# Output-projection weights split ahead of time, and DMA issue spread over the Sync, Scalar and GpSimd queues

A Trainium2 kernel in Tile, reviewed for correctness before it was run.

## The reference

~~~python
import math
import jax, jax.numpy as jnp
from jax import lax
import numpy as np
D_MODEL = 1024
BATCH = 1
SEQ = 2048
DEPTH = 1
PLE_DIM = 256
D_MIX_SSD = D_MODEL
D_MIX_CONV = D_MODEL
D_MIX = D_MIX_SSD + D_MIX_CONV
SSD_HEAD_DIM = 64
SSD_HEADS = D_MIX_SSD // SSD_HEAD_DIM
SSD_GROUPS = 2
HEADS_PER_GROUP = SSD_HEADS // SSD_GROUPS
D_STATE = 64
SSD_CONV_W = 4
CHUNK = 128
SSD_CONV_DIM = D_MIX_SSD + 2 * SSD_GROUPS * D_STATE
SC_CONV_W = 3
IN_SPLITS = [SSD_CONV_DIM, SSD_HEADS, D_MIX_SSD, D_MIX_CONV, D_MIX_CONV, D_MIX_CONV, D_MIX_CONV]
IN_COLS = sum(IN_SPLITS)
EPS = 1e-6
kernel_name = "hybrid_ssd_shortconv_parallel_heads"
def rmsnorm(x, w):
    xf = x.astype(jnp.float32)
    xf = xf * lax.rsqrt(jnp.mean(xf * xf, axis=-1, keepdims=True) + EPS)
    return (xf * w.astype(jnp.float32)).astype(x.dtype)
def causal_dwconv(u, w, b=None):
    k_w = w.shape[0]
    length = u.shape[1]
    up = jnp.pad(u, ((0, 0), (k_w - 1, 0), (0, 0)))
    y = up[:, 0:length] * w[0]
    for k in range(1, k_w):
        y = y + up[:, k:k + length] * w[k]
    if b is not None:
        y = y + b
    return y
def segsum(a):
    t = a.shape[-1]
    cs = jnp.cumsum(a, axis=-1)
    diff = cs[..., :, None] - cs[..., None, :]
    mask = jnp.tril(jnp.ones((t, t), dtype=bool))
    return jnp.where(mask, diff, -jnp.inf)
def ssd_chunked(x, dt, a, b_mat, c_mat, d_skip):
    bsz, length, _, _ = x.shape
    nc = length // CHUNK
    g, r, p, n = SSD_GROUPS, HEADS_PER_GROUP, SSD_HEAD_DIM, D_STATE
    xd = (x * dt[..., None]).reshape(bsz, nc, CHUNK, g, r, p)
    bc = b_mat.reshape(bsz, nc, CHUNK, g, n)
    cc = c_mat.reshape(bsz, nc, CHUNK, g, n)
    adt = (dt * a).reshape(bsz, nc, CHUNK, g, r).transpose(0, 3, 4, 1, 2)
    a_cs = jnp.cumsum(adt, axis=-1)
    decay_in = jnp.exp(segsum(adt))
    cb = jnp.einsum("bclgn,bcsgn->bgcls", cc, bc)
    y_diag = jnp.einsum("bgrcls,bcsgrp->bclgrp", cb[:, :, None] * decay_in, xd)
    decay_states = jnp.exp(a_cs[..., -1:] - a_cs).transpose(0, 3, 4, 1, 2)
    states = jnp.einsum("bclgn,bclgrp->bcgrpn", bc, xd * decay_states[..., None])
    init = jnp.zeros_like(states[:, :1])
    states = jnp.concatenate([init, states], axis=1)
    totals = jnp.pad(a_cs[..., -1], ((0, 0), (0, 0), (0, 0), (1, 0)))
    decay_chunk = jnp.exp(segsum(totals))
    new_states = jnp.einsum("bgrzc,bcgrpn->bzgrpn", decay_chunk, states)
    prev_states = new_states[:, :-1]
    decay_out = jnp.exp(a_cs).transpose(0, 3, 4, 1, 2)
    y_off = jnp.einsum("bclgn,bcgrpn->bclgrp", cc, prev_states) * decay_out[..., None]
    y = (y_diag + y_off).reshape(bsz, length, SSD_HEADS, p)
    return y + d_skip[:, None] * x
def hybrid_layer(x, p_i, norm_pre, norm_post, w_in, ssd_conv_w, ssd_conv_b, dt_bias,
                 a_log, d_skip, ssd_norm, sc_conv_w, w_out, w_ple_gate, w_ple_proj):
    bsz, length, _ = x.shape
    h = rmsnorm(x, norm_pre)
    proj = h @ w_in
    idx = list(np.cumsum(IN_SPLITS)[:-1])
    xbc, dt_raw, z_ssd, sc_h, sc_b, sc_c, z_sc = jnp.split(proj, idx, axis=-1)
    xbc = jax.nn.silu(causal_dwconv(xbc, ssd_conv_w, ssd_conv_b))
    xs, bm, cm = jnp.split(xbc, [D_MIX_SSD, D_MIX_SSD + SSD_GROUPS * D_STATE], axis=-1)
    xs = xs.reshape(bsz, length, SSD_HEADS, SSD_HEAD_DIM)
    bm = bm.reshape(bsz, length, SSD_GROUPS, D_STATE)
    cm = cm.reshape(bsz, length, SSD_GROUPS, D_STATE)
    dt = jax.nn.softplus(dt_raw + dt_bias)
    a = -jnp.exp(a_log)
    y_ssd = ssd_chunked(xs, dt, a, bm, cm, d_skip).reshape(bsz, length, D_MIX_SSD)
    yz = (y_ssd * jax.nn.silu(z_ssd)).reshape(bsz, length, SSD_GROUPS, D_MIX_SSD // SSD_GROUPS)
    y_ssd = rmsnorm(yz, ssd_norm.reshape(SSD_GROUPS, -1)).reshape(bsz, length, D_MIX_SSD)
    v = causal_dwconv(sc_c * sc_h, sc_conv_w)
    y_sc = sc_b * v * jax.nn.silu(z_sc)
    mix = jnp.concatenate([y_ssd, y_sc], axis=-1) @ w_out
    x = x + rmsnorm(mix, norm_post)
    gate = jax.nn.sigmoid(x @ w_ple_gate)
    return x + gate * (p_i @ w_ple_proj)
def setup_inputs(seed: int = 0) -> dict:
    key = jax.random.key(seed)
    ks = jax.random.split(key, 16)
    f32 = jnp.float32
    x = jax.random.normal(ks[0], (BATCH, SEQ, D_MODEL), f32)
    p = jax.random.normal(ks[1], (DEPTH, BATCH, SEQ, PLE_DIM), f32)
    norm_pre = 1.0 + 0.05 * jax.random.normal(ks[2], (DEPTH, D_MODEL), f32)
    norm_post = 1.0 + 0.05 * jax.random.normal(ks[3], (DEPTH, D_MODEL), f32)
    w_in = jax.random.normal(ks[4], (DEPTH, D_MODEL, IN_COLS), f32) * D_MODEL ** -0.5
    ssd_conv_w = jax.random.normal(ks[5], (DEPTH, SSD_CONV_W, SSD_CONV_DIM), f32) * SSD_CONV_W ** -0.5
    ssd_conv_b = 0.02 * jax.random.normal(ks[6], (DEPTH, SSD_CONV_DIM), f32)
    dt0 = jnp.exp(jax.random.uniform(ks[7], (DEPTH, SSD_HEADS), f32,
                                     math.log(1e-3), math.log(1e-1)))
    dt_bias = dt0 + jnp.log(-jnp.expm1(-dt0))
    a_log = jnp.log(jax.random.uniform(ks[8], (DEPTH, SSD_HEADS), f32, 1.0, 16.0))
    d_skip = 1.0 + 0.05 * jax.random.normal(ks[9], (DEPTH, SSD_HEADS), f32)
    ssd_norm = 1.0 + 0.05 * jax.random.normal(ks[10], (DEPTH, D_MIX_SSD), f32)
    sc_conv_w = jax.random.normal(ks[11], (DEPTH, SC_CONV_W, D_MIX_CONV), f32) * SC_CONV_W ** -0.5
    w_out = jax.random.normal(ks[12], (DEPTH, D_MIX, D_MODEL), f32) * D_MIX ** -0.5
    w_ple_gate = jax.random.normal(ks[13], (DEPTH, D_MODEL, D_MODEL), f32) * D_MODEL ** -0.5
    w_ple_proj = jax.random.normal(ks[14], (DEPTH, PLE_DIM, D_MODEL), f32) * (0.5 * PLE_DIM ** -0.5)
    return {"x": x, "p": p, "norm_pre": norm_pre, "norm_post": norm_post, "w_in": w_in,
            "ssd_conv_w": ssd_conv_w, "ssd_conv_b": ssd_conv_b, "dt_bias": dt_bias,
            "a_log": a_log, "d_skip": d_skip, "ssd_norm": ssd_norm, "sc_conv_w": sc_conv_w,
            "w_out": w_out, "w_ple_gate": w_ple_gate, "w_ple_proj": w_ple_proj}
def reference(x, p, norm_pre, norm_post, w_in, ssd_conv_w, ssd_conv_b, dt_bias, a_log,
              d_skip, ssd_norm, sc_conv_w, w_out, w_ple_gate, w_ple_proj):
    for i in range(DEPTH):
        x = hybrid_layer(x, p[i], norm_pre[i], norm_post[i], w_in[i], ssd_conv_w[i],
                         ssd_conv_b[i], dt_bias[i], a_log[i], d_skip[i], ssd_norm[i],
                         sc_conv_w[i], w_out[i], w_ple_gate[i], w_ple_proj[i])
    return x
_drawn_inputs = setup_inputs
def setup_inputs(seed=0):
    import zlib
    import numpy as np
    out = dict(_drawn_inputs(seed))
    spreads = {}
    factors = {'ssd_conv_b': 3.442}
    for name, (base, spread) in spreads.items():
        noise = np.random.default_rng([zlib.crc32(name.encode()), seed]).standard_normal(out[name].shape)
        drawn = base * np.exp(spread * noise) if base else spread * noise
        out[name] = __import__('jax').numpy.asarray(drawn.astype(out[name].dtype))
    for name, factor in factors.items():
        out[name] = (out[name] * factor).astype(out[name].dtype)
    return out
~~~

## The kernel before

This version passed the check below.

Parts that the change does not touch are left out, as marked.

~~~python
from contextlib import ExitStack
import concourse.bass as bass
import concourse.tile as tile
from concourse import mybir
from concourse._compat import with_exitstack
F32 = mybir.dt.float32
F32R = mybir.dt.float32r
AF = mybir.ActivationFunctionType
ALU = mybir.AluOpType
PSUM = bass.MemoryType.PSUM
DRAM = bass.MemoryType.DRAM
NOSYNC = mybir.DependencyInfo(mybir.DependencyClass.NoSync, mybir.DependencyReason.DATA)
P = 128
D = 1024
T = 2048
KD = D // P
KM = 2 * KD
TB = 1024
NB = T // TB
TG = 512
NG = T // TG
NH = 16
CH = 128
NCH = TB // CH
EPS = 1e-6
T_C, T_B, T_XS, T_Z, T_H, T_GB, T_GC, T_ZS = 0, 1, 2, 10, 18, 26, 34, 42
NT = 50
C_CW, C_CB, C_SW, C_PRE, C_POST, C_SN, C_DS = 0, 40, 50, 74, 82, 90, 98
C_DTB, C_AL = 106, 122
NCOL = 138
K_ID, K_TRI, K_SUF, K_I16 = 0, 128, 256, 384
NCST = 400
ORDER = (1, 5, 6, 3, 7, 2, 4)
ORDER0 = (1, 2, 5, 6, 3, 7, 4)
BANK = {1: "X", 6: "X", 7: "X", 4: "X", 5: "Z", 3: "Z", 2: "Y"}
OPENS = (1, 5, 2)
FIRST = ORDER[:4]
GORDER = (1, 2, 6, 5, 3, 7, 4)
GATES = ([(p, n) for p in (1, 2, 6) for n in range(4)]
# ... lines 40 to 42 left out
def hybrid_kernel(ctx: ExitStack, tc: tile.TileContext, xT, pT, w_t, w_dt, w_o, w_g, w_p, cols_d, cst_d, outT):
    nc = tc.nc
    V, S, G, TE = nc.vector, nc.scalar, nc.gpsimd, nc.tensor
    const = ctx.enter_context(tc.tile_pool(name="const", bufs=1))
    pw = ctx.enter_context(tc.tile_pool(name="pw", bufs=6))
    pact = ctx.enter_context(tc.tile_pool(name="pact", bufs=4))
    praw = ctx.enter_context(tc.tile_pool(name="praw", bufs=9))
    dram = ctx.enter_context(tc.tile_pool(name="dram", bufs=1, space=DRAM))
    yz_d = [dram.tile([KD, P, TB], F32, name=f"yz_d{b}") for b in range(NB)]
    t_d = {b: dram.tile([7, 4, P, TG], F32, name=f"t_d{b}") for b in range(1, NB)}
    xs_d = [dram.tile([KD, P, TB], F32, name=f"xs_d{b}") for b in range(NB)]
    gz_d = [dram.tile([KD, P, TB], F32, name=f"gz_d{b}") for b in range(NB)]
    cb_d = [dram.tile([2, P, TB], F32, name=f"cb_d{b}") for b in range(NB)]
    part_d = [dram.tile([KD, P, TG], F32, name=f"part_d{g}") for g in range(NG)]
    ysc_d = [dram.tile([KD, P, TB], F32, name=f"ysc_d{b}") for b in range(NB)]
    ple_d = [dram.tile([KD, P, TB], F32, name=f"ple_d{b}") for b in range(NB)]
    grs_d = [dram.tile([2, TB], F32, name=f"grs_d{b}") for b in range(NB)]
    rs_d = [dram.tile([1, TB], F32, name=f"rs_d{b}") for b in range(NB)]
    rs2_d = [dram.tile([1, TG], F32, name=f"rs2_d{g}") for g in range(NG)]
    acs_d = [dram.tile([NH, TB], F32, name=f"acs_d{b}") for b in range(NB)]
    so_d = [dram.tile([2, P, 2, TG], F32, name=f"so_d{d}") for d in range(KD)]
    sg_d = [dram.tile([7, P, 2, TG], F32, name=f"sg_d{n}") for n in range(KD // 2)]
    cols = const.tile([P, NCOL], F32, name="cols")
    epsc = const.tile([P, 2], F32, name="epsc")
    G.memset(epsc[:, 0:1], EPS)
    G.memset(epsc[:, 1:2], 4.0 * EPS)
    ones_d = const.tile([P, P], F32, name="ones_d")
    G.memset(ones_d, 1.0 / D)
    cst = const.tile([P, NCST], F32, name="cst")
# ... lines 72 to 75 left out
    nea = const.tile([P, NH], F32, name="nea")
    ds2 = const.tile([P, KD], F32, name="ds2")
    halo_x = const.tile([P, 10, 3], F32, name="halo_x")
    halo_s = const.tile([P, KD, 2], F32, name="halo_s")
    sm = lambda n: [const.tile([P, NH, NCH], F32, name=f"{n}_{b}") for b in range(NB)]
# ... lines 81 to 86 left out
    class Weights:
        SLOTS = 6
        def __init__(self, seq):
            self.seq, self.n, self.ready = seq, 0, []
        def fill(self, n):
            while self.n < len(self.seq) and len(self.ready) < n:
                name, fill = self.seq[self.n]
                sp = pw.tile([P, 2, 4, P], F32R, tag="wsp", name=f"ws_{name}", bufs=self.SLOTS)
# ... lines 95 to 100 left out
    def load_w(src, name, pool):
        kn, cn = src.shape[1:]
        raw = pool.tile([P, 4, P], F32, tag="wraw", name=f"wr_{name}")
        nc.sync.dma_start(raw[:, :kn, :cn], src)
        return raw
    def split_w(sp, raw, kn=4):
        S.copy(sp[:, 0, :kn, :], raw[:, :kn, :])
        V.tensor_tensor(sp[:, 1, :kn, :], raw[:, :kn, :], sp[:, 0, :kn, :].bitcast(F32), ALU.subtract)
    def direct(src, name, pool):
        return name, lambda sp: split_w(sp, load_w(src, name, pool), src.shape[1])
    def stored(src, name):
        return name, lambda sp: nc.sync.dma_start(sp.bitcast(F32).rearrange("p a k c -> p a (k c)"), src)
    def split_dt(halves, name, pool):
        def fill(sp):
            raws = [load_w(w_dt[:, 4 * h:4 * h + 4, :], f"{name}_{h}", pool)[:, :, :NH] for h in halves]
# ... lines 116 to 125 left out
    def wino_pieces(src, order, pairs, nkk, name, pool):
# ... lines 127 to 129 left out
        def fill(p, pr, kk):
            def f(sp):
# ... lines 132 to 135 left out
                elif p == 5:
                    s["c"], s["d"] = raw(pr, kk, 1, 0), raw(pr, kk, 1, 1)
                    s["e"] = pool.tile([P, 4, P], F32, tag="wraw", name=f"wr_{name}_{label(pr)}_e{kk}")
# ... lines 139 to 151 left out
                elif p == 2:
                    if "b" not in s:
                        s["b"] = raw(pr, kk, 0, 1)
                    split_w(sp, s["b"])
                else:
                    split_w(sp, s["d"])
            return f
        return [(f"{name}_{label(pr)}_{p}_{kk}", fill(p, pr, kk)) for p in order for pr in pairs for kk in range(nkk)]
    def split_act(src, name, p, pool=None):
        a = (pool or pact).tile([P, 2, TG], F32R, tag=f"act{p}", name=f"act_{name}")
        S.copy(a[:, 0, :], src)
        V.tensor_tensor(a[:, 1, :], src, a[:, 0, :].bitcast(F32), ALU.subtract)
        return a
    PASSES = ((0, 0), (0, 1), (1, 0))
    def mm3(outs, k0, kn, n):
        for k in range(kn):
            for q, (a, b) in enumerate(PASSES):
                for out, sp, act in outs:
                    TE.matmul(out, sp[:, a, (k0 + k) % 4, :], act[k0 + k][:, b, :],
                              start=k0 + k == 0 and q == 0, stop=k0 + k == n - 1 and q == 2)
    def open_bank(first, inst):
        if first is None:
            return inst
        tc.add_manual_dep(inst.ins, first.ins.name, NOSYNC, reason="bank opened first")
        return first
    def inv_rms(row_d, accs, eps, name, banks, scale=1.0):
        n = len(accs)
        ps = banks(name)
        for g, acc in enumerate(accs):
            TE.matmul(ps[32 * g:32 * g + 32, :], ones_d[:, 0:32], acc, start=True, stop=True, skip_group_check=True)
        row = accs[0]
        S.copy(row[:32 * n, :], ps[:32 * n, :])
        for g in range(n):
            nc.sync.dma_start(row_d.rearrange("a (g t) -> (a g) t", t=TG)[g:g + 1, :], row[32 * g:32 * g + 1, :])
        q = const.tile([P, 4 * TG // P], F32, tag="rq", name=f"{name}_q")[:, :n * TG // P]
        col_d = row_d.rearrange("a (p q) -> (a p) q", q=n * TG // P)
        nc.sync.dma_start(q, col_d)
        S.activation(q, q, AF.Sqrt, bias=eps, scale=scale)
        V.reciprocal(q, q)
        nc.sync.dma_start(col_d, q)
    class Wino:
        def __init__(self, stack, part, nkk, n, wc=8):
            self.part, self.nkk, self.n = part, nkk, n
            pool = lambda nm, bufs, **k: stack.enter_context(tc.tile_pool(name=f"{part}{nm}", bufs=bufs, **k))
            self.ph = pool("h", 4)
            self.pactx = pool("actx", 4)
            self.pc = pool("c", wc)
            self.pb = pool("b", 8, space=PSUM)
        def bank(self, name):
            return self.pb.tile([P, TG], F32, tag="wb", name=f"{self.part}_{name}")
        def tmp(self, name):
            return self.pc.tile([P, self.n], F32, tag="wc", name=f"{self.part}_{name}")
        def refill(self, acts, name, order, l1, l2):
            h1, h2 = {}, {}
            for p in order:
                acts[p] = []
                for k in range(4):
# ... lines 209 to 211 left out
                    if p == 1:
                        src = t0
                    elif p == 5:
                        src = t0
                        V.tensor_tensor(src, t1, t0, ALU.subtract)
# ... lines 217 to 232 left out
        def multiply(self, W, name, order, pairs, acts, evac, meanwhile=None):
            n, per = self.n, TG // self.n
            bank, keep = {}, {}
            for p in order:
                for pr in pairs:
                    key = pr, BANK[p]
                    if p in OPENS:
                        bank[key] = self.bank(f"{name}_{label(pr)}{BANK[p]}")
                    out = bank[key][:, :n]
                    nk = 4 * self.nkk
                    for k in range(nk):
                        if k % 4 == 0:
                            sp = W.next()
                        t = acts[p][k // per]
                        ts_ = slice((k % per) * n, (k % per + 1) * n)
                        for q, (a, b) in enumerate(PASSES):
                            TE.matmul(out, sp[:, a, k % 4, :], t[:, b, ts_], start=p in OPENS and k == 0 and q == 0,
                                      stop=k == nk - 1 and q == 2, skip_group_check=True)
                    if p in (1, 5, 6):
                        keep[pr, p] = self.tmp(f"{name}_{label(pr)}_{p}")
                        S.copy(keep[pr, p], out)
                    elif p == 3:
                        evac(pr, (0, 1), out, keep[pr, 6])
                    elif p == 7:
                        evac(pr, (1, 1), out, keep[pr, 5])
                    elif p == 2:
                        evac(pr, (0, 0), out, keep[pr, 1])
                    else:
                        evac(pr, (1, 0), out, None)
# ... lines 262 to 266 left out
    tiles.update({("z", j): (T_Z + j, T_Z + j + 4) for j in range(4)})
    tiles["cb", 0] = (T_C, T_B)
    short = lambda j: [("gc", j), ("gb", j)]
    heads_ = lambda j: [("xs", j), ("z", j)]
    order_ = [short(0), short(1), heads_(0), short(2), [("cb", 0)], short(3), heads_(1), short(4), heads_(2), short(5),
              short(6), heads_(3), short(7)]
    groups = [(b, prs, ORDER if b or n else ORDER0) for b in range(NB) for n, prs in enumerate(order_)]
    seq = [direct(w_p[d], f"p_{d}", praw) for d in range(KD)]
    for b, prs, order in groups:
        src = lambda pr, i, jj, kk: w_t[tiles[pr][i], :, 4 * jj:4 * jj + 4, :]
        pieces = wino_pieces(src, order, prs, 1, f"A{b}", praw)
        seq += pieces
        if ("cb", 0) in prs:
            seq += [split_dt(hv, f"{b}_dt_{len(hv)}{hv[0]}", praw) for hv in ((0,), (1,), (0, 1))]
    for t in range(0, NG, 2):
        seq += [stored(so_d[d][q], f"os{t}_{d}_{q}") for d in range(KD) for q in range(2)]
    for t in range(0, NG, 2):
        seq += [direct(w_o[d, :, 4 * q:4 * q + 4, :], f"o{t}_{d}_{q}", praw) for d in range(KD) for q in (0, 1)]
    for t in range(0, NG, 2):
        seq += [stored(sg_d[n][p - 1], f"g{t}_{p}_{n}") for p, n in GATES]
    W = Weights(seq)
    acts_o = [[None] * KM for _ in range(NG)]
    with ExitStack() as st:
        A = Wino(st, "A", 1, TG, wc=9)
        sc = st.enter_context(tc.tile_pool(name="sc", bufs=3))
        def wide(name):
            return sc.tile([P, TB], F32, tag="v", name=name)
        def padded(name):
            return sc.tile([P, 3 + TB], F32, tag="u", name=name, bufs=2)
        def first_input():
            rs = wide("rs_0")
            acc = wide("ssq_0")
            h1, h2, pa = {}, {}, {}
            sqs = []
            for i in range(4):
                t = pact.tile([P, 2, TG], F32R, tag="act6", name=f"A_sq_{i}").bitcast(F32)
# ... lines 303 to 327 left out
            def inverse(half):
# ... lines 329 to 332 left out
                q = const.tile([P, TG // P], F32, tag="rq0", name=f"rq_0{half}")
# ... lines 334 to 358 left out
            for k in range(4):
                h1[k] = A.ph.tile([P, 2, TG], F32, tag="h1", name=f"A_h1_0{k}")
                h2[k, 0] = A.ph.tile([P, TG], F32, tag="h2", name=f"A_h2_0{k}0")
                h2[k, 1] = A.pactx.tile([P, 2, TG], F32R, tag="act7", name=f"A_h2_0{k}1").bitcast(F32)[:, 0, :]
# ... lines 363 to 386 left out
        def later_ssq(b):
            acc = [A.ph.tile([P, TG], F32, tag="h2", name=f"A_ssq_{b}{g}") for g in range(2)]
            for k in range(KD):
                t = A.ph.tile([P, 2, TG], F32, tag="h1", name=f"A_xq_{b}{k}")
# ... lines 391 to 396 left out
        def prepare(b):
            def loads(k):
                rs, t, u = (A.ph.tile([P, 2, TG], F32, tag="h1", name=f"A_{n}_{b}{k}") for n in ("rsx", "hx", "hy"))
# ... lines 400 to 405 left out
            for k in range(4):
# ... lines 407 to 409 left out
                p5, p6, p7, p4 = (A.ph.tile([P, TG], F32, tag="h2", name=f"A_t{p}_{b}{k}") for p in (5, 6, 7, 4))
# ... lines 411 to 416 left out
                if k < 3:
                    ready = loads(k + 1)
                yield
        def later_input(b):
            for p in ORDER:
                acts[b][p] = []
                for k in range(0, 4, 2):
                    t = A.ph.tile([P, 2, TG], F32, tag="h1", name=f"A_T{p}_{b}{k}")
# ... lines 425 to 429 left out
        def later_weights():
            def keep(to, src, name):
                t = A.ph.tile([P, 2, TG], F32R, tag="h1", name=name)
                S.copy(t[:, 0, :], src)
                V.tensor_tensor(t[:, 1, :], src, t[:, 0, :].bitcast(F32), ALU.subtract)
                nc.sync.dma_start(to, t.bitcast(F32))
            def loads(n):
                w = []
                for i, h in ((0, 0), (0, 1), (1, 1), (1, 0)):
                    w.append(A.ph.tile([P, TG], F32, tag="h2", name=f"A_g{n}_{i}{h}"))
                    nc.sync.dma_start(w[-1].rearrange("p (k c) -> p k c", c=P), w_g[n + 4 * i, :, 4 * h:4 * h + 4, :])
                return w
            for n in range(KD // 2):
                a, b, d, c = loads(n)
                yield
                for p, src, op in ((1, a, None), (2, b, None), (4, d, None), (5, d, (c, d, ALU.add)),
                                   (7, c, (c, a, ALU.subtract)), (6, a, (a, d, ALU.subtract)), (3, b, (b, a, ALU.add))):
                    if op:
                        V.tensor_tensor(src, *op)
                    keep(sg_d[n][p - 1], src, f"A_gs{n}_{p}")
                    yield
            ahead = []
            for n in range(2 * KD + 3):
                if n < 2 * KD:
                    d, q = divmod(n, 2)
                    ahead.append(A.ph.tile([P, TG], F32, tag="h2", name=f"A_o{d}_{q}"))
                    nc.sync.dma_start(ahead[n].rearrange("p (k c) -> p k c", c=P),
                                      w_o[d, :, 4 * (q + 2):4 * (q + 2) + 4, :])
                if n >= 3:
                    d, q = divmod(n - 3, 2)
                    keep(so_d[d][q], ahead[n - 3], f"A_os{d}_{q}")
                    yield
        def mixes_ahead():
            for tg in range(2):
                for k in range(KD, KM, 2):
                    t = A.ph.tile([P, 2, TG], F32, tag="h1", name=f"mraw_{tg}_{k}")
                    b, o = divmod(tg * TG, TB)
                    nc.sync.dma_start(t, ysc_d[b][k - KD:k - KD + 2, :, o:o + TG].rearrange("k p t -> p k t"))
                    for i in range(2):
# ... lines 469 to 472 left out
        def project_dt(b):
            wd = [W.next(i) for i in range(3)]
            dtT = wide(f"dtT_{b}")[:32]
            for g, parts in enumerate((((0, 1), (1, 2)), ((0, 7), (2, 3)))):
                ps = A.bank(f"dt_{b}{g}")
                for i, (w, p) in enumerate(parts):
                    for k in range(4):
                        for q in range(2):
                            TE.matmul(ps, wd[w][:, q, k, :], acts[b][p][k][:, q, :], start=i == 0 and k == 0 and q == 0,
                                      stop=i == 1 and k == 3 and q == 1)
                S.copy(dtT[:, g * TG:(g + 1) * TG], ps[:32])
            return dtT
        def step_dt(b, dtT):
# ... lines 486 to 489 left out
            s_ = const.tile([P, NH, NCH], F32, tag="dts_", name=f"dts__{b}")
# ... lines 491 to 519 left out
        class Conv:
            def __init__(self, b, idx, to):
                self.b, self.idx, self.to, self.u = b, idx, to, [None, None]
            def take(self, ij, in0, in1):
# ... lines 524 to 549 left out
        class Gate:
            def __init__(self, b, j):
                self.b, self.j, self.z = b, j, [None, None]
            def take(self, ij, in0, in1):
# ... lines 554 to 572 left out
        class ShortIn:
            def __init__(self, b, j):
                self.b, self.j, self.blk = b, j, {}
            def take(self, ij, in0, in1):
# ... lines 577 to 597 left out
        class ShortOut:
            def __init__(self, b, j):
                self.b, self.j, self.blk = b, j, {}
            def take(self, ij, in0, in1):
# ... lines 602 to 640 left out
        for b, prs, order in groups:
            to = {pr: takes(b, pr) for pr in prs}
            n = order_.index(prs)
            mean = None
            if n == len(order_) - 1:
                mean = later_input(b + 1) if b + 1 < NB else mixes_ahead()
            elif n == 0 and b == 0:
                mean = first
            elif b and 0 < n < 10 and ("cb", 0) not in prs:
                mean = (next(gw, None) for _ in range(7))
            A.multiply(W, str(b), order, prs, acts[b], lambda pr, *a: to[pr].take(*a), mean)
            for _ in mean or ():
                pass
# ... lines 654 to 659 left out
            if b + 1 < NB:
                if n == 3:
                    ssq1 = later_ssq(b + 1)
                if n == 5:
                    inv_rms(rs_d[b + 1], ssq1, epsc[:, 0:1], f"ssq{b + 1}", A.bank)
                    prep = prepare(b + 1)
                if n in (6, 7, 8, 9, 10):
                    next(prep, None)
    class InOrder:
        def __init__(self, engine):
            self.engine, self.last = engine, None
        def __getattr__(self, name):
            f = getattr(self.engine, name)
            def call(*a, **k):
                inst = f(*a, **k)
                if self.last is not None:
                    tc.add_manual_dep(inst.ins, self.last.ins.name, NOSYNC, reason="in the order of the trace")
# ... lines 677 to 679 left out
    TE = InOrder(TE)
    pss = ctx.enter_context(tc.tile_pool(name="pss", bufs=3, space=PSUM))
    psm = ctx.enter_context(tc.tile_pool(name="psm", bufs=2, space=PSUM))
    class Loads:
        def __init__(self, stack, name, bufs):
            self.pool, self.ready = stack.enter_context(tc.tile_pool(name=name, bufs=bufs)), {}
        def begin(self, kind, *at):
            if (kind, *at) in self.ready:
                return
            t = self.ready[(kind, *at)] = self.pool.tile([P, 2, TG], F32, tag="ld", name="_".join(map(str, (kind, *at))))
            b, o = divmod(at[0] * TG, TB)
            if kind == "gn":
                src = grs_d[b][:, o:o + TG].partition_broadcast(P)
            else:
                if kind == "mraw":
                    k = at[1]
                    src = yz_d[b][k:k + 2, :, o:o + TG] if k < KD else ysc_d[b][k - KD:k - KD + 2, :, o:o + TG]
                elif kind == "pe":
                    src = ple_d[b][at[1]:at[1] + 2, :, o:o + TG]
                elif kind == "part":
                    src = part_d[at[0]][at[1]:at[1] + 2]
                else:
                    src = xT[at[1]:at[1] + 2, :, at[0] * TG:(at[0] + 1) * TG]
                src = src.rearrange("k p t -> p k t")
            nc.sync.dma_start(t, src)
        def get(self, *key):
            self.begin(*key)
            return self.ready[key]
    def mix_load(L, tg, k):
        if k == 0:
# ... lines 710 to 718 left out
    def ssd_bank(name):
        return pss.tile([P, 2, TG], F32, tag="ssd", name=name)[:, 0, :]
    def mm_bank(name):
        return psm.tile([P, TG], F32, tag="mm", name=name)
    L = Loads(ctx, "pld", 3)
    def mix_tile(raws, tg, k):
        acts_o[tg][KD + k] = split_act(raws.pop(k), f"m_{tg}_{KD + k}", FIRST[2 * (tg % 2) + k // 4])
    def mixes(tg, k0):
# ... lines 727 to 729 left out
    with ExitStack() as st:
        t4 = st.enter_context(tc.tile_pool(name="t4", bufs=2))
        pg_ = st.enter_context(tc.tile_pool(name="pg", bufs=1))
        per = st.enter_context(tc.tile_pool(name="per", bufs=1))
        carry = per.tile([P, 4, P], F32, name="carry")
        no = lambda: None
        def under():
            new, unit, raws = [], 0, {}
            def load_raw(tg, k):
                t = praw.tile([P, 4, P], F32, tag="wraw", name=f"mraw_{tg}_{KD + k}").rearrange("p k c -> p (k c)")
                b, o = divmod(tg * TG, TB)
                nc.sync.dma_start(t, ysc_d[b][k, :, o:o + TG])
                raws[k] = t
            for t in range(0, NG, 2):
                for dp in range(0, KD, 2):
# ... lines 745 to 750 left out
                    for tg in (t, t + 1):
                        for di in range(2):
# ... lines 753 to 766 left out
                            o = t4.tile([P, TG], F32, tag="po", name=f"po_{tg}_{dp + di}")
# ... lines 768 to 782 left out
        def late_load(k, tag):
            t = t4.tile([P, 2, TG], F32, tag=tag, name=f"mraw_1_{k}" if k is not None else "gn_1", bufs=4 if tag == "xs" else 2)
# ... lines 785 to 791 left out
        def heads(b):
            s = {}
            def begin():
                s["ct"] = pg_.tile([P, TB], F32, tag="ct", name=f"ct_{b}")
                nc.sync.dma_start(s["ct"], cb_d[b][0])
                s["bt"] = t4.tile([P, TB], F32, tag="gz", name=f"bt_{b}")
                nc.sync.dma_start(s["bt"], cb_d[b][1])
                s["gsb"] = [pg_.tile([P, TB], F32, tag=f"gsb{gr}", name=f"gsb_{b}{gr}") for gr in range(2)]
                s["btok"] = pg_.tile([P, NCH, P], F32, tag="btok", name=f"btok_{b}")
                s["ssum"] = [per.tile([P, TB], F32, tag=f"ssum{gr}", name=f"ssum_{b}{gr}") for gr in range(2)]
            def step_g():
                pg = [flat(pss.tile([P, 2, TG], F32, tag="ssd", name=f"pg_{b}{gr}")) for gr in range(2)]
# ... lines 804 to 813 left out
            def step_btok():
                pb = flat(pss.tile([P, 2, TG], F32, tag="ssd", name=f"pb_{b}"))
# ... lines 816 to 819 left out
            def pair(j):
                jts = (j, j + 4)
                xd, xdd, xs, gz, st = [None, None], [None, None], [None, None], [None, None], {}
                def loads(gr):
                    xs[gr] = t4.tile([P, TB], F32, tag="xs", name=f"xs_{b}{jts[gr]}", bufs=4)
                    nc.sync.dma_start(xs[gr], xs_d[b][jts[gr]])
                def transposes(gr):
                    jt = jts[gr]
                    px = flat(pss.tile([P, 2, TG], F32, tag="ssd", name=f"px_{b}{jt}"))
# ... lines 829 to 831 left out
                    xd[gr] = t4.tile([P, NCH, P], F32, tag="xd", name=f"xd_{b}{jt}")
                    xdd[gr] = t4.tile([P, NCH, P], F32, tag="xdd", name=f"xdd_{b}{jt}")
# ... lines 834 to 838 left out
                def decays():
                    st["ea"] = t4.tile([P, 2, TB], F32, tag="ea", name=f"ea_{b}{j}", bufs=1)
# ... lines 841 to 844 left out
                def gates_load(gr):
                    gz[gr] = t4.tile([P, TB], F32, tag="gz", name=f"gz_{b}{jts[gr]}")
                    nc.sync.dma_start(gz[gr], gz_d[b][jts[gr]])
                def states():
                    pst = flat(pss.tile([P, 2, TG], F32, tag="ssd", name=f"pst_{b}{j}"))
# ... lines 850 to 853 left out
                    sp_ = t4.tile([P, NCH, P], F32, tag="sprev", name=f"sprev_{b}{j}", bufs=1)
# ... lines 855 to 869 left out
                def mask_load(gr, hh):
                    h = 2 * jts[gr] + hh
                    m = st["m", gr, hh] = t4.tile([P, NCH, CH], F32, tag="m", name=f"m_{b}{h}", bufs=4)
# ... lines 873 to 879 left out
                def offsets():
                    st["py"] = [flat(pss.tile([P, 2, TG], F32, tag="ssd", name=f"py_{b}{jt}")) for jt in jts]
# ... lines 882 to 892 left out
                def outputs(gr):
                    jt = jts[gr]
                    py = st["py"][gr]
                    for c in range(NCH):
                        cs = slice(c * CH, (c + 1) * CH)
                        for hh in range(2):
                            hs = slice(64 * hh, 64 * hh + 64)
                            open_bank(st["bank"][gr, c // 4, hh],
                                      TE.matmul(py[hs, cs], xd[gr][:, c, hs], st["m", gr, hh][:, c, :], start=False, stop=True,
                                                skip_group_check=True))
                    yv, sq, ssum = xs[gr], gz[gr], s["ssum"][gr]
                    V.scalar_tensor_tensor(yv, yv, ds2[:, jt:jt + 1], py, ALU.mult, ALU.add)
# ... lines 905 to 919 left out
                        "offsets": offsets, "out0": lambda: outputs(0), "out1": lambda: outputs(1)}
            def group_norms():
                inv_rms(grs_d[b], [s["ssum"][gr][:, g * TG:(g + 1) * TG] for gr in range(2) for g in range(2)],
                        epsc[:, 1:2], f"pn_{b}", ssd_bank, scale=2.0)
            return begin, [step_g, step_btok], [pair(j) for j in range(4)], group_norms
        steps = []
        pairs, norms, begins, gs = [], [], [], []
        for b in range(NB):
            begin, g, prs, norm = heads(b)
            begins.append(begin)
            gs.append(g)
            norms.append(norm)
            pairs += prs
        NJ = len(pairs) // NB
        both = lambda *fs: lambda: [f() for f in fs]
# ... lines 935 to 937 left out
        for n, p in enumerate(pairs):
            b, j = divmod(n, NJ)
            q = pairs[n + 1] if n + 1 < len(pairs) else dict.fromkeys(p, no)
            fresh = j == NJ - 1 and b + 1 < NB
            last = n == len(pairs) - 1
            steps += [both(p["states"], q["xs0"], q["xs1"]),
                      both(p["m01"], *(lambda a=a: late_load(*a) for a in ((None, "xdd"), (0, "xdd"), (2, "xs")) if last)),
# ... lines 945 to 956 left out
        for n, step in enumerate(steps):
            step()
            while units < lead + (total - lead) * n / (len(steps) - 1):
                next(filler, None)
                units += 1
# ... lines 962 to 967 left out
    TE = nc.tensor
    with ExitStack() as st:
        px = st.enter_context(tc.tile_pool(name="px", bufs=NG * KD + 4))
        L3 = Loads(st, "pl3", 3)
        pp = st.enter_context(tc.tile_pool(name="pp", bufs=2))
        x2s_, ssq_, rs_, sp_ = {}, {}, {}, {}
        evac = []
        def out_proj(t):
            for tg in (t, t + 1):
                x2s_[tg] = [None] * KD
                ssq_[tg] = pp.tile([P, TG], F32, tag="ssq", name=f"ssq2_{tg}")
            order = [(tg, d + i) for d in range(0, KD, 2) for tg in (t, t + 1) for i in range(2)]
            pairs = list(dict.fromkeys((tg, d - d % 2) for tg, d in order)) + [(t + 2, 0)]
            sp, banks = {}, {}
            for tg, d in order:
                i, at = d % 2, (tg, d - d % 2)
                x2, ssq = x2s_[tg], ssq_[tg]
                if at not in banks:
                    banks[at] = pss.tile([P, 2, TG], F32, tag="ssd", name=f"mo_{tg}_{d}")
                    L3.begin("part", *at)
                    if t == 0:
                        L3.begin("part", *pairs[pairs.index(at) + 1])
                ps, pt = banks[at], L3.get("part", *at)
                if tg == t:
                    held = 2 * len(sp)
                    sp[d] = [W.next(held + q) for q in range(2)]
                for q in range(2):
# ... lines 995 to 997 left out
                x2[d] = px.tile([P, TG], F32, tag="x2", name=f"x2_{tg}_{d}")
# ... lines 999 to 1001 left out
                else:
                    sq = pp.tile([P, TG], F32, tag="sq2", name=f"sq2_{tg}_{d}")
# ... lines 1004 to 1006 left out
        def norm(tg, unit, lag):
            def sums():
                ssq = ssq_[tg].rearrange("k (p c) -> k c p", c=TG // P)
                ps = mm_bank(f"pn2_{tg}")
                for c in range(TG // P):
                    TE.matmul(ps[:, c:c + 1], ssq[:, c, :], ones_d[:, 0:1], start=True, stop=True)
                q = const.tile([P, TG // P], F32, tag="rq2", name=f"rq2_{tg}")
                S.activation(q, ps[:, 0:TG // P], AF.Sqrt, bias=epsc[:, 0:1])
                V.reciprocal(q, q)
                nc.sync.dma_start(rs2_d[tg].rearrange("a (p c) -> (a p) c", c=TG // P), q)
                rs = rs_[tg] = pp.tile([P, TG], F32, tag="rs2", name=f"rs2_{tg}")
                nc.sync.dma_start(rs, rs2_d[tg].partition_broadcast(P))
            after(unit, sums)
        def residual(tg, d):
            x2, xk = x2s_[tg], L3.get("xres", tg, d)
            for i in range(2):
                first = V.scalar_tensor_tensor(x2[d + i], x2[d + i], col(C_POST + d + i), rs_[tg], ALU.mult, ALU.mult)
                tc.add_manual_dep(first.ins, evac[-1].ins.name, NOSYNC, reason="in the order of the trace")
                V.tensor_tensor(x2[d + i], x2[d + i], xk[:, i, :], ALU.add)
        def tmp(name):
            return px.tile([P, TG], F32, tag="x2", name=name)
        ops_, sums_ = {}, {}
        def operand(t, g, k):
            p = GORDER[g]
            b11, b12, b21, b22 = x2s_[t][k], x2s_[t + 1][k], x2s_[t][4 + k], x2s_[t + 1][4 + k]
            new = lambda: praw.tile([P, 4, P], F32, tag="wraw", name=f"t{p}_{t}{k}").rearrange("p k c -> p (k c)")
            if p == 6:
# ... lines 1034 to 1036 left out
                V.tensor_tensor(src, sums_[5, k], b22, ALU.subtract)
            elif p == 7:
                src = new()
                V.tensor_tensor(src, b12, b22, ALU.subtract)
            elif p == 4:
                src = sums_[6, k]
                V.tensor_tensor(src, b21, src, ALU.add)
            else:
                src = {1: b11, 2: b21, 5: sums_.get((5, k)), 3: b22}[p]
            ops_.setdefault((t, p), []).append(split_act(src, f"x2s_{t}_{p}{k}", FIRST[(g + 7 * (t // 2)) % 4]))
        def gate_seven(t):
            pair = lambda name: pss.tile([P, 2, TG], F32, tag="ssd", name=f"mg_{t}_{name}")
            bank, keep = {}, {}
            def finish(tg, d, in0, in1):
                th = in1
                if in1 is None:
                    th = tmp(f"gth_{tg}_{d}")
                    S.activation(th, in0, AF.Tanh, scale=0.5)
                else:
                    V.tensor_tensor(th, in0, in1, ALU.add)
                    S.activation(th, th, AF.Tanh, scale=0.5)
                i = d % 2
                evac.append(V.scalar_tensor_tensor(th, th, 1.0, L.get("pe", tg, d - i)[:, i, :], ALU.add, ALU.mult))
                V.scalar_tensor_tensor(th, th, 0.5, x2s_[tg][d], ALU.mult, ALU.add)
                nc.sync.dma_start(outT[d, :, tg * TG:(tg + 1) * TG], th)
            def at(p, n):
                return {2: (t, n), 3: (t + 1, n), 7: (t + 1, n + 4), 4: (t, n + 4)}.get(p)
            for m, (p, n) in enumerate(GATES):
                if m + 2 < len(GATES) and GATES[m + 2][1] % 2 == 0 and at(*GATES[m + 2]):
                    L.begin("pe", *at(*GATES[m + 2]))
                if p == 1 and n % 2 == 0:
                    tile_ = pair(f"X{n}")
                    bank["X", n], bank["X", n + 1] = tile_[:, 0, :], tile_[:, 1, :]
                elif p in (2, 5):
                    if n == 0:
                        tile_ = pair(f"Y{p}")
                        bank[BANK[p], 0], bank[BANK[p], 1] = tile_[:, 0, :], tile_[:, 1, :]
                    elif n >= 2:
                        bank[BANK[p], n] = mm_bank(f"mg_{t}_Y{p}{n}")
                out, sp = bank[BANK[p], n], W.next()
                steps = [(k, a, b) for k in range(3, -1, -1) for a, b in ((0, 1), (0, 0), (1, 0))]
                for m_, (k, a, b) in enumerate(steps):
                    TE.matmul(out, sp[:, a, k, :], ops_[t, p][k][:, b, :], start=p in OPENS and m_ == 0, stop=m_ == 11,
                              skip_group_check=True)
                if p in (1, 5, 6):
                    keep[p, n] = tmp(f"kp_{t}_{p}{n}")
                    S.copy(keep[p, n], out)
                else:
                    finish(*at(p, n), out, keep.get(({2: 1, 3: 6, 7: 5, 4: 0}[p], n)))
                yield
        plan = {}
        def after(unit, *steps):
            plan.setdefault(unit, []).extend(steps)
        def second(tg, at_norm, at_res, lag):
            norm(tg, at_norm, lag)
            for d, u in zip((0, 4, 2, 6), at_res):
                after(u - lag, lambda d=d: L3.begin("xres", tg, d))
                after(u, lambda d=d: residual(tg, d))
        def operands_at(t, gs, *units):
            for k in range(4):
                for g in gs:
                    after(units[k * len(units) // 4], lambda g=g, k=k: operand(t, g, k))
        def mixes_at(tg, *units):
            m = mixes(tg, 0)
            for n, u in enumerate(units):
                after(u, *m[2 * n:2 * n + 2])
        L3.begin("part", 0, 0)
        mixes_at(2, 12, 13, 14, 14)
        mixes_at(3, 15, 15, 16, 17)
# ... lines 1106 to 1129 left out
_OUTS = [((KD, P, T), 'float32')]
# ... lines 1131 to 1165 left out
def kernel(**inputs):
# ... lines 1167 to 1173 left out
    for name, a in _lay_out(inputs).items():
        arrays[f"in_{name}_dram"] = a
        args.append(nc.dram_tensor(f"in_{name}_dram", a.shape, _mybir.dt.from_np(a.dtype), kind="ExternalInput").ap())
    for i, (shape, dtype) in enumerate(_OUTS):
        dt = _mybir.dt.from_np(_np.dtype(dtype))
        args.append(nc.dram_tensor(f"out_{i}_dram", shape, dt, kind="ExternalOutput").ap())
# ... lines 1180 to 1185 left out
~~~

## The change

The first half of `w_o` is now split into its two float32r parts during the second block's input projection and kept in `so_d`, as the second half already was. The output projection then only streams finished weights and needs no splitting on ScalarE and VectorE. A scheduling edge ties each early split to the latest traced matmul so that it does not run ahead of the main work. The group-norm transfers, the last stage's `L3` loads and most output stores move off the Sync queue onto the GpSimd and Scalar queues, each output store being issued one result late.

~~~diff
--- before.py
+++ after.py
@@ -59,9 +59,9 @@
     grs_d = [dram.tile([2, TB], F32, name=f"grs_d{b}") for b in range(NB)]
     rs_d = [dram.tile([1, TB], F32, name=f"rs_d{b}") for b in range(NB)]
     rs2_d = [dram.tile([1, TG], F32, name=f"rs2_d{g}") for g in range(NG)]
     acs_d = [dram.tile([NH, TB], F32, name=f"acs_d{b}") for b in range(NB)]
-    so_d = [dram.tile([2, P, 2, TG], F32, name=f"so_d{d}") for d in range(KD)]
+    so_d = [dram.tile([4, P, 2, TG], F32, name=f"so_d{d}") for d in range(KD)]
     sg_d = [dram.tile([7, P, 2, TG], F32, name=f"sg_d{n}") for n in range(KD // 2)]
     cols = const.tile([P, NCOL], F32, name="cols")
     epsc = const.tile([P, 2], F32, name="epsc")
     G.memset(epsc[:, 0:1], EPS)
@@ -173,23 +173,23 @@
         if first is None:
             return inst
         tc.add_manual_dep(inst.ins, first.ins.name, NOSYNC, reason="bank opened first")
         return first
-    def inv_rms(row_d, accs, eps, name, banks, scale=1.0):
+    def inv_rms(row_d, accs, eps, name, banks, scale=1.0, by=nc.sync):
         n = len(accs)
         ps = banks(name)
         for g, acc in enumerate(accs):
             TE.matmul(ps[32 * g:32 * g + 32, :], ones_d[:, 0:32], acc, start=True, stop=True, skip_group_check=True)
         row = accs[0]
         S.copy(row[:32 * n, :], ps[:32 * n, :])
         for g in range(n):
-            nc.sync.dma_start(row_d.rearrange("a (g t) -> (a g) t", t=TG)[g:g + 1, :], row[32 * g:32 * g + 1, :])
+            by.dma_start(row_d.rearrange("a (g t) -> (a g) t", t=TG)[g:g + 1, :], row[32 * g:32 * g + 1, :])
         q = const.tile([P, 4 * TG // P], F32, tag="rq", name=f"{name}_q")[:, :n * TG // P]
         col_d = row_d.rearrange("a (p q) -> (a p) q", q=n * TG // P)
-        nc.sync.dma_start(q, col_d)
+        by.dma_start(q, col_d)
         S.activation(q, q, AF.Sqrt, bias=eps, scale=scale)
         V.reciprocal(q, q)
-        nc.sync.dma_start(col_d, q)
+        by.dma_start(col_d, q)
     class Wino:
         def __init__(self, stack, part, nkk, n, wc=8):
             self.part, self.nkk, self.n = part, nkk, n
             pool = lambda nm, bufs, **k: stack.enter_context(tc.tile_pool(name=f"{part}{nm}", bufs=bufs, **k))
@@ -245,10 +245,11 @@
                             sp = W.next()
                         t = acts[p][k // per]
                         ts_ = slice((k % per) * n, (k % per + 1) * n)
                         for q, (a, b) in enumerate(PASSES):
-                            TE.matmul(out, sp[:, a, k % 4, :], t[:, b, ts_], start=p in OPENS and k == 0 and q == 0,
-                                      stop=k == nk - 1 and q == 2, skip_group_check=True)
+                            self.product = TE.matmul(
+                                out, sp[:, a, k % 4, :], t[:, b, ts_], start=p in OPENS and k == 0 and q == 0,
+                                stop=k == nk - 1 and q == 2, skip_group_check=True)
                     if p in (1, 5, 6):
                         keep[pr, p] = self.tmp(f"{name}_{label(pr)}_{p}")
                         S.copy(keep[pr, p], out)
                     elif p == 3:
@@ -278,11 +279,11 @@
         seq += pieces
         if ("cb", 0) in prs:
             seq += [split_dt(hv, f"{b}_dt_{len(hv)}{hv[0]}", praw) for hv in ((0,), (1,), (0, 1))]
     for t in range(0, NG, 2):
-        seq += [stored(so_d[d][q], f"os{t}_{d}_{q}") for d in range(KD) for q in range(2)]
+        seq += [stored(so_d[d][q], f"os{t}_{d}_{q}") for d in range(KD) for q in (2, 3)]
     for t in range(0, NG, 2):
-        seq += [direct(w_o[d, :, 4 * q:4 * q + 4, :], f"o{t}_{d}_{q}", praw) for d in range(KD) for q in (0, 1)]
+        seq += [stored(so_d[d][q], f"o{t}_{d}_{q}") for d in range(KD) for q in (0, 1)]
     for t in range(0, NG, 2):
         seq += [stored(sg_d[n][p - 1], f"g{t}_{p}_{n}") for p, n in GATES]
     W = Weights(seq)
     acts_o = [[None] * KM for _ in range(NG)]
@@ -429,9 +430,10 @@
                 yield
         def later_weights():
             def keep(to, src, name):
                 t = A.ph.tile([P, 2, TG], F32R, tag="h1", name=name)
-                S.copy(t[:, 0, :], src)
+                hi = S.copy(t[:, 0, :], src)
+                tc.add_manual_dep(hi.ins, A.product.ins.name, NOSYNC, reason="in the order of the trace")
                 V.tensor_tensor(t[:, 1, :], src, t[:, 0, :].bitcast(F32), ALU.subtract)
                 nc.sync.dma_start(to, t.bitcast(F32))
             def loads(n):
                 w = []
@@ -448,16 +450,16 @@
                         V.tensor_tensor(src, *op)
                     keep(sg_d[n][p - 1], src, f"A_gs{n}_{p}")
                     yield
             ahead = []
-            for n in range(2 * KD + 3):
-                if n < 2 * KD:
-                    d, q = divmod(n, 2)
+            parts = [(d, q) for h in (2, 0) for d in range(KD) for q in (h, h + 1)]
+            for n in range(len(parts) + 3):
+                if n < len(parts):
+                    d, q = parts[n]
                     ahead.append(A.ph.tile([P, TG], F32, tag="h2", name=f"A_o{d}_{q}"))
-                    nc.sync.dma_start(ahead[n].rearrange("p (k c) -> p k c", c=P),
-                                      w_o[d, :, 4 * (q + 2):4 * (q + 2) + 4, :])
+                    nc.sync.dma_start(ahead[n].rearrange("p (k c) -> p k c", c=P), w_o[d, :, 4 * q:4 * q + 4, :])
                 if n >= 3:
-                    d, q = divmod(n - 3, 2)
+                    d, q = parts[n - 3]
                     keep(so_d[d][q], ahead[n - 3], f"A_os{d}_{q}")
                     yield
         def mixes_ahead():
             for tg in range(2):
@@ -645,9 +647,9 @@
             if n == len(order_) - 1:
                 mean = later_input(b + 1) if b + 1 < NB else mixes_ahead()
             elif n == 0 and b == 0:
                 mean = first
-            elif b and 0 < n < 10 and ("cb", 0) not in prs:
+            elif b and 0 < n < 12 and ("cb", 0) not in prs:
                 mean = (next(gw, None) for _ in range(7))
             A.multiply(W, str(b), order, prs, acts[b], lambda pr, *a: to[pr].take(*a), mean)
             for _ in mean or ():
                 pass
@@ -680,10 +682,10 @@
     TE = InOrder(TE)
     pss = ctx.enter_context(tc.tile_pool(name="pss", bufs=3, space=PSUM))
     psm = ctx.enter_context(tc.tile_pool(name="psm", bufs=2, space=PSUM))
     class Loads:
-        def __init__(self, stack, name, bufs):
-            self.pool, self.ready = stack.enter_context(tc.tile_pool(name=name, bufs=bufs)), {}
+        def __init__(self, stack, name, bufs, by):
+            self.pool, self.ready, self.by = stack.enter_context(tc.tile_pool(name=name, bufs=bufs)), {}, by
         def begin(self, kind, *at):
             if (kind, *at) in self.ready:
                 return
             t = self.ready[(kind, *at)] = self.pool.tile([P, 2, TG], F32, tag="ld", name="_".join(map(str, (kind, *at))))
@@ -700,9 +702,9 @@
                     src = part_d[at[0]][at[1]:at[1] + 2]
                 else:
                     src = xT[at[1]:at[1] + 2, :, at[0] * TG:(at[0] + 1) * TG]
                 src = src.rearrange("k p t -> p k t")
-            nc.sync.dma_start(t, src)
+            self.by.dma_start(t, src)
         def get(self, *key):
             self.begin(*key)
             return self.ready[key]
     def mix_load(L, tg, k):
@@ -719,9 +721,9 @@
     def ssd_bank(name):
         return pss.tile([P, 2, TG], F32, tag="ssd", name=name)[:, 0, :]
     def mm_bank(name):
         return psm.tile([P, TG], F32, tag="mm", name=name)
-    L = Loads(ctx, "pld", 3)
+    L = Loads(ctx, "pld", 3, nc.sync)
     def mix_tile(raws, tg, k):
         acts_o[tg][KD + k] = split_act(raws.pop(k), f"m_{tg}_{KD + k}", FIRST[2 * (tg % 2) + k // 4])
     def mixes(tg, k0):
         load = [lambda k=k0 + 2 * n: mix_load(L, tg, k) for n in range(4)]
@@ -919,9 +921,9 @@
                         "m00": mk(0, 0), "m01": mk(0, 1), "m10": mk(1, 0), "m11": mk(1, 1), "states": states,
                         "offsets": offsets, "out0": lambda: outputs(0), "out1": lambda: outputs(1)}
             def group_norms():
                 inv_rms(grs_d[b], [s["ssum"][gr][:, g * TG:(g + 1) * TG] for gr in range(2) for g in range(2)],
-                        epsc[:, 1:2], f"pn_{b}", ssd_bank, scale=2.0)
+                        epsc[:, 1:2], f"pn_{b}", ssd_bank, scale=2.0, by=G)
             return begin, [step_g, step_btok], [pair(j) for j in range(4)], group_norms
         steps = []
         pairs, norms, begins, gs = [], [], [], []
         for b in range(NB):
@@ -967,9 +969,9 @@
             acts_o[1][k] = split_act(late[k - k % 2][:, k % 2, :], f"m_1_{k}", FIRST[2 + k // 4])
     TE = nc.tensor
     with ExitStack() as st:
         px = st.enter_context(tc.tile_pool(name="px", bufs=NG * KD + 4))
-        L3 = Loads(st, "pl3", 3)
+        L3 = Loads(st, "pl3", 3, G)
         pp = st.enter_context(tc.tile_pool(name="pp", bufs=2))
         x2s_, ssq_, rs_, sp_ = {}, {}, {}, {}
         evac = []
         def out_proj(t):
@@ -1012,11 +1014,11 @@
                     TE.matmul(ps[:, c:c + 1], ssq[:, c, :], ones_d[:, 0:1], start=True, stop=True)
                 q = const.tile([P, TG // P], F32, tag="rq2", name=f"rq2_{tg}")
                 S.activation(q, ps[:, 0:TG // P], AF.Sqrt, bias=epsc[:, 0:1])
                 V.reciprocal(q, q)
-                nc.sync.dma_start(rs2_d[tg].rearrange("a (p c) -> (a p) c", c=TG // P), q)
+                G.dma_start(rs2_d[tg].rearrange("a (p c) -> (a p) c", c=TG // P), q)
                 rs = rs_[tg] = pp.tile([P, TG], F32, tag="rs2", name=f"rs2_{tg}")
-                nc.sync.dma_start(rs, rs2_d[tg].partition_broadcast(P))
+                G.dma_start(rs, rs2_d[tg].partition_broadcast(P))
             after(unit, sums)
         def residual(tg, d):
             x2, xk = x2s_[tg], L3.get("xres", tg, d)
             for i in range(2):
@@ -1045,9 +1047,9 @@
                 src = {1: b11, 2: b21, 5: sums_.get((5, k)), 3: b22}[p]
             ops_.setdefault((t, p), []).append(split_act(src, f"x2s_{t}_{p}{k}", FIRST[(g + 7 * (t // 2)) % 4]))
         def gate_seven(t):
             pair = lambda name: pss.tile([P, 2, TG], F32, tag="ssd", name=f"mg_{t}_{name}")
-            bank, keep = {}, {}
+            bank, keep, done = {}, {}, []
             def finish(tg, d, in0, in1):
                 th = in1
                 if in1 is None:
                     th = tmp(f"gth_{tg}_{d}")
@@ -1057,9 +1059,11 @@
                     S.activation(th, th, AF.Tanh, scale=0.5)
                 i = d % 2
                 evac.append(V.scalar_tensor_tensor(th, th, 1.0, L.get("pe", tg, d - i)[:, i, :], ALU.add, ALU.mult))
                 V.scalar_tensor_tensor(th, th, 0.5, x2s_[tg][d], ALU.mult, ALU.add)
-                nc.sync.dma_start(outT[d, :, tg * TG:(tg + 1) * TG], th)
+                for to, src in done:
+                    S.dma_start(to, src)
+                done[:] = [(outT[d, :, tg * TG:(tg + 1) * TG], th)]
             def at(p, n):
                 return {2: (t, n), 3: (t + 1, n), 7: (t + 1, n + 4), 4: (t, n + 4)}.get(p)
             for m, (p, n) in enumerate(GATES):
                 if m + 2 < len(GATES) and GATES[m + 2][1] % 2 == 0 and at(*GATES[m + 2]):
@@ -1082,8 +1086,11 @@
                     keep[p, n] = tmp(f"kp_{t}_{p}{n}")
                     S.copy(keep[p, n], out)
                 else:
                     finish(*at(p, n), out, keep.get(({2: 1, 3: 6, 7: 5, 4: 0}[p], n)))
+                if m == len(GATES) - 1:
+                    for to, src in done:
+                        nc.sync.dma_start(to, src)
                 yield
         plan = {}
         def after(unit, *steps):
             plan.setdefault(unit, []).extend(steps)
~~~

## The check

The check is the build for the chip, then a run in the instruction-level simulator with its race detector on. The run must end, and the outputs must be finite and agree with the reference within bounds. The ways it can end:

A. it passes
B. a data race: two accesses to the same memory (SBUF, PSUM or DRAM) that nothing orders, a PSUM bank conflict among them
C. a semaphore race: a wait that different increments can meet, or an increment or clear that is not ordered with a wait and can change what the wait sees
D. deadlock or hang: instructions wait on each other for ever, whether the build finds the cycle, the simulator stops, or the run times out
E. NaN or inf turns up in an output or on the way
F. wrong values: finite, but they differ from the reference by more than the check allows
G. a read of memory that was never written or still holds another tile's data, or an access out of bounds
H. the build refuses the kernel: no space, an operand or instruction that the hardware rules do not allow, or a check of the builder such as low-precision accumulation
I. the chip stops the program with an error

## The review, before the run

**Are all of `so_d` and `sg_d` written before they are read?** This is the first risk, because an unwritten DRAM part would read as NaN.
- `later_weights` yields 4·(1+7) = 32 times for the gate weights.
- `parts` holds 2·8·2 = 32 entries. The loop runs 35 times and yields when `n >= 3`, so 32 more times. The total is 64, and every `keep` precedes its yield.
- `order_` has 13 groups. `0 < n < 12` without the `cb` group (n = 4) leaves ten groups of seven steps, so 70 calls in block 1.
- `for _ in mean or (): pass` drains whatever `multiply` did not take, so 70 covers 64. The old bound of 10 gave 56 and would have been too small.
- The `stored` entries follow all A pieces in `seq`, with at most six slots of look-ahead. Their reads are traced during n = 12 at the earliest, after the last write, and Tile orders the DRAM write before the read.

**Indices and layout.** `keep(so_d[d][q], …)` receives `w_o[d, :, 4*q:4*q+4, :]`. The readers take q in (2, 3) for `os` and (0, 1) for `o`, the same chunks as before. `[P, 2, TG]` matches `[P, 2, 4, P]`. The high and low parts come from the same copy and subtract as `split_w`, so numerics are unchanged.

**`h2` and `h1` slots.** At step n the live `ahead` tiles are n-3 to n, which is four in four buffers. Tile n-4 had its last reader in the previous step. `mixes_ahead` starts using `h1` at n = 12, after the generator is exhausted. `later_ssq` and `prepare` run only in block 0.

**The new edge.** `tc.add_manual_dep(hi.ins, A.product.ins.name, NOSYNC, …)` joins a ScalarE copy to a TensorE matmul; the NoSync uses shown earlier stay on one engine. It carries no data: the copy touches `h1`/`h2` tiles, the matmul touches weights, activations and PSUM. No semaphore is needed for correctness. The edge always points backwards in the trace, and nothing the matmul needs waits on a later split, so no cycle arises. `A.product` is set by `multiply` before the first `keep`, since groups before n = 1 have already run. A builder objection to a cross-engine edge is the remaining doubt, and this line deserves the least trust.

**Delayed output stores.** `done` holds one pair. Each `finish` issues the previous pair on ScalarE, and the final unit flushes the last on Sync. Each `gate_seven` therefore stores sixteen results, none dropped or repeated. `done[:] =` mutates in place, so the closure sees it.

**`x2` slots.** There are 36. W's order puts both `out_proj` calls before the first gate, so 32 hold residual tiles and four hold the p = 1 products. Each p = 2 finish frees a residual tile and, after its store, a product tile. The store of the fourth is traced only at the next finish, which could look like one slot short. Its only dependency is the last write of `th`, so the scheduler can place it while a later `kp_` copy waits. No deadlock follows. The tile stays held until the store has read it.

**Queue changes.** `inv_rms(..., by=G)` writes `grs_d`, reads it as columns and writes it back, across different views of one Tile DRAM tile. The same dependencies existed on Sync; only the issuing engine differs. The DMA page of the Trainium skill says completion semaphores, not queue identity, order dependent transfers, and Tile supplies them. All these transfers are F32 to F32 plain copies, legal from GpSimd, and none touches PSUM. `L3` keeps three buffers and its order.

**Space.** No SBUF or PSUM allocation changes; only `so_d` in DRAM grows. `wraw` has fewer users than before.

**PSUM.** Matmul operands, start flags and banks are unchanged; `self.product =` only records the instruction.

Chances: A 0.89, B 0.02, C 0.01, D 0.03, E 0.005, F 0.01, G 0.01, H 0.02, I 0.005.
Forecast: A

## The result

The version passed the check. It also gave the right result on a Trainium2 chip.

## Why

The run passed, and the printed lines close most of the risky places by counting.

**Every part of `so_d` is written before it is read.** `later_weights` yields 4·(1 + 7) = 32 times for the gate weights. `parts` has 32 entries, and each gives one more yield, so 64 steps are needed. `order_` has 13 groups with `("cb", 0)` at n = 4. The condition `0 < n < 12` therefore admits ten groups of `range(7)`, which is 70 steps, and `for _ in mean or (): pass` drains what `multiply` left over.

The old bound `n < 10` admits eight groups, or 56 steps. That covered the earlier 32 + 16 = 48. Kept with the longer list, and if no line left out advances `gw`, it would have left the last eight entries of `parts` unwritten: `so_d[4]` to `so_d[7]`, q in (0, 1). The second list of `stored` entries would then have read memory that was never written (not run).

**Indices.** The writer stores chunk q of `w_o` at `so_d[d][q]`, with `parts[n - 3]` naming the tile `ahead[n - 3]`. The `os` entries read `q in (2, 3)` and the `o` entries read `q in (0, 1)`. Before the change, slots 0 and 1 held chunks 2 and 3. Leaving `range(2)` in the `os` list would have multiplied the second half of the mix by the first half's weights: finite and wrong (not run).

**Numerics.** `keep` does the same copy and subtract as `split_w`, and the DRAM round trip is a bitcast to F32 on both sides. The two float32r parts are the same as before.

**`h2` slots.** At step n the live tiles are n-3 to n, four in `pool("h", 4)`. The load of `ahead[n]` needs the slot of n-4, whose `keep` is earlier in the trace.

**The new edge.** `tc.add_manual_dep(hi.ins, A.product.ins.name, NOSYNC, ...)` joins a ScalarE copy to a matmul already traced. The copy and the matmul share no tile, so no semaphore is needed, and the edge points backwards. The build accepted it. `product` is set only inside `multiply`, and the generator is first advanced in block 1 at n = 1, so the attribute exists.

**Delayed stores.** Each `finish` issues the pair left by the one before and replaces it through `done[:] =`. The last unit flushes the remainder on Sync before its `yield`. Without that flush, one `[P, TG]` piece of `outT` per call would never have been stored (not run).

**Engines.** `inv_rms(..., by=G)`, the `rs2_d` pair and `L3` change only the issuing queue. `grs_d` is now written from GpSimd, while the `gn` load of `L` is issued from Sync. The DMA page of the Trainium skill says that only a completion semaphore orders such transfers, on one queue or on two. Tile derives those waits from the tile accesses, so nothing depended on their sharing Sync. The moved copies are F32 to F32, and none touches PSUM.

**What is not settled.** No run isolates one of these edits. The full order of `GATES` and the later readers of the residual tiles are left out, so the slot count of `px` cannot be completed from the printed lines. That no deadlock arose there rests on the run. The result does not show whether the cross-engine edge changed the schedule, or whether the change saved time.

## On a chip

A simulator pass leaves open how the GpSimd-issued transfers behave on real queues: the DMA page of the Trainium skill says their descriptors are written by software, and Vector operations in a two-port mode can hold that up. The chip run gave the right result, so correctness is shown for that run; speed is not shown.

## The review in hindsight

The forecast was right. The step that decided it was the yield count: "The total is 64" against "70 calls in block 1", with the remark that the old bound "gave 56 and would have been too small". That compared the longer list with the widened loop bound and closed the one place where an unwritten read was likely. The follow-up on `done` and its final flush closed another risk, a piece of `outT` never stored.

One step was firmer than the printed code allows. "Each p = 2 finish frees a residual tile" and the split of the 36 slots into 32 and four assume that no later operand still reads those tiles and that no other temporary has come from `px` by then. The lines for p = 6 and the rest of `GATES` are left out, so this was an inference. The conclusion drawn from it, no deadlock, agrees with the run.

## What to carry to other kernels

When a producer driven in small steps is given more work, count its yields against the calls that drive it, and check that the last write comes before the first read. When stores are delayed by one result, check that the last one is flushed before the generator's final yield. When a DMA moves to another engine, check that each dependent pair is ordered by a completion wait and that the transfer is legal there; where a DMA reads what an earlier DMA wrote, sharing a queue is no substitute for that wait.
